# Three transformer blocks with streamed weights and several kinds of attention

A Trainium2 kernel in raw Bass, and a series of changes to it. Each change is traced through the code, then its result is given.

The SP engine streams weight chunks of 2048 fp32 values per partition through `ring`, which has eight slots. Three `landed` semaphores count arrivals, and the PE raises `c.used` once for each chunk it has finished. The PE multiplies and transposes into the eight banks of `ps`, and ScalarE and VectorE move the results to SBUF. Each compute engine is a `Lane` with one semaphore that counts its steps; `v` and `s` wait for their own engine's last step and for the tokens they are given, and `fence` makes PE, ScalarE and VectorE wait for each other. The program is built twice, so that `plan` supplies the steps per loop iteration that turn the waits inside `loop` into expressions of the index.

## The inputs

The reference program's inputs, by name, type and shape:

~~~text
x: float32 [1, 256, 1024]
norm_gain: float32 [2, 1024]
final_gain: float32 [1024]
rel_bias: float32 [32, 8]
w_in_even: float32 [1, 1024, 2832]
gla_w_up: float32 [1, 16, 256]
gla_b_up: float32 [1, 256]
gla_norm_gain: float32 [1, 128]
swa_sinks: float32 [1, 8]
w_out_even: float32 [1, 1024, 1024]
w_in_odd: float32 [1, 1024, 2560]
w_out_odd: float32 [1, 1024, 1024]
p_2: float32 [2, 1, 256, 256]
positions_2: int32 [1, 256]
ln_mix_2: float32 [2, 1024]
ln_ffn_2: float32 [2, 1024]
ln_ple_2: float32 [2, 1024]
a_w_in_2: float32 [1, 1024, 3072]
a_lambda_2: float32 [1, 4, 64]
a_subln_2: float32 [1, 128]
a_conv_w_2: float32 [1, 512, 3]
a_w_out_2: float32 [1, 1024, 1024]
ffn_w1_2: float32 [1, 1024, 2816]
ffn_w3_2: float32 [1, 1024, 2816]
ffn_w2_2: float32 [1, 2816, 1024]
c_w_in_2: float32 [1, 1024, 2048]
c_ln_g_2: float32 [1, 1024]
c_ln_b_2: float32 [1, 1024]
c_w_s_2: float32 [1, 8, 128, 128]
c_b_s_2: float32 [1, 8, 128]
c_w_out_2: float32 [1, 1024, 1024]
router_w_2: float32 [1, 1024, 8]
moe_w1_2: float32 [1, 8, 1024, 2816]
moe_w3_2: float32 [1, 8, 1024, 2816]
moe_w2_2: float32 [1, 8, 2816, 1024]
ple_gate_2: float32 [2, 1024, 1024]
ple_proj_2: float32 [2, 256, 1024]
final_norm_2: float32 [1024]
meta_tokens_3: float32 [16, 1024]
attn_norm_g_3: float32 [1, 1024]
w_in_3: float32 [1, 1024, 2536]
mla_q_norm_g_3: float32 [1, 256]
w_uq_3: float32 [1, 256, 768]
mla_kv_norm_g_3: float32 [1, 128]
w_ukv_3: float32 [1, 128, 1024]
w_o_3: float32 [1, 1024, 1024]
ffn_norm_g_3: float32 [1, 1024]
w_gate_3: float32 [1, 1024, 2816]
w_up_3: float32 [1, 1024, 2816]
w_down_3: float32 [1, 2816, 1024]
final_norm_g_3: float32 [1024]
~~~

## The kernel

This version passes the check below. Parts that the changes do not touch are left out, as marked.

~~~python
from contextlib import contextmanager
import concourse.bass as bass
from concourse import mybir
F32 = mybir.dt.float32
I32 = mybir.dt.int32
U32 = mybir.dt.uint32
ALU = mybir.AluOpType
ACT = mybir.ActivationFunctionType
AX_X = mybir.AxisListType.X
ENG = mybir.EngineType
ds = bass.ds
P = 128
D = 1024
KT = D // P
SEQ = 256
NT = SEQ // P
META = 16
KEYS3 = META + SEQ
CHUNK = 2048
CW = CHUNK // KT
RING = 8
LAND = 3
FF = 2816
FG = FF // (2 * P)
NEXP = 8
TOPK3 = 64
NEG = -1.0e30
TAKEN = -3.0e38
PI = 3.141592653589793
N_IN1, N_OUT, N_ODD, N_IN2, N_CIN, N_IN3 = 12, 4, 10, 12, 8, 10
FFN_CHUNKS = 3 * FG
CONSTS = {}
# ... lines 33 to 38 left out
N_CONST = _at
COLS = {}
# ... lines 41 to 46 left out
N_COLS = _at
ROWS = {}
# ... lines 49 to 53 left out
N_ROWS = _at
class Lane:
    def __init__(self, name, eng, sem):
        self.name, self.e, self.sem = name, eng, sem
        self.n = 0
        self.turn = 0
        self.seen = {}
    def now(self):
        return (self.sem, self.turn + self.n if self.n else 0)
    def did(self, ins):
        ins.then_inc(self.sem, 1)
        self.n += 1
        return self.now()
    def wait(self, *tokens):
        for token in tokens:
            if token is None:
                continue
            sem, value = token
            if type(value) is int:
                if value <= self.seen.get(sem.num, 0):
                    continue
                self.seen[sem.num] = value
            self.e.wait_ge(sem, value)
class Core:
    def __init__(self, nc, plan):
        self.nc, self.plan = nc, plan
        self.T = Lane("pe", nc.tensor, nc.alloc_semaphore("pe_steps"))
        self.A = Lane("act", nc.scalar, nc.alloc_semaphore("act_steps"))
        self.V = Lane("dve", nc.vector, nc.alloc_semaphore("dve_steps"))
        self.G = Lane("pool", nc.gpsimd, nc.alloc_semaphore("pool_steps"))
        self.landed = [nc.alloc_semaphore(f"chunk_landed{k}") for k in range(LAND)]
        self.used = nc.alloc_semaphore("chunk_used")
        self.chunk = 0
        self.loops = 0
    def buf(self, name, shape, dtype=F32):
        return self.nc.alloc_sbuf_tensor(name, shape, dtype)
    @contextmanager
    def loop(self, n, lanes):
        self.loops += 1
        me = self.loops
        start = {lane.name: lane.n for lane in lanes}
        per = {lane.name: self.plan.get((me, lane.name), 0) for lane in lanes}
        kind = {"pe": ENG.PE, "act": ENG.Activation, "dve": ENG.DVE, "pool": ENG.Pool}
        with self.nc.Fori(0, n, engines=tuple(kind[lane.name] for lane in lanes)) as i:
            before = {lane.name: lane.turn for lane in lanes}
            for lane in lanes:
                lane.turn = lane.turn + i * per[lane.name]
            def label(name, lane):
                self.plan[me, name] = (lane.n - start[lane.name],)
            def prev(name, lane):
                offset = self.plan.get((me, name), (0,))[0]
                return (lane.sem, lane.turn + (start[lane.name] + offset - per[lane.name]))
            yield i, label, prev
            for lane in lanes:
                steps = lane.n - start[lane.name]
                self.plan[me, lane.name] = steps
                lane.turn = before[lane.name]
                lane.n = start[lane.name] + n * steps
def stream_weights(c, stream, ring):
    sp = c.nc.sync
    n = stream.shape[0]
    body = RING * LAND
    landed_by = sp.alloc_register("sp_landed_by")
    freed_by = sp.alloc_register("sp_freed_by")
    def load(static, turn):
        in_loop = type(turn) is not int
        if in_loop:
            sp.reg_add(freed_by, freed_by, 1)
            if static % LAND == 0:
                sp.reg_add(landed_by, landed_by, 16)
        if in_loop or static >= RING:
            sp.wait_ge(c.used, freed_by if in_loop else static - RING + 1)
        if in_loop or static >= LAND:
            sp.wait_ge(c.landed[static % LAND], landed_by if in_loop else 16 * (static // LAND))
        sp.dma_start(ring[:, static % RING, :], stream[turn * body + static]).then_inc(c.landed[static % LAND], 16)
    first = min(body, n)
    for k in range(first):
        load(k, 0)
    turns = (n - first) // body
    if turns:
        sp.reg_mov(freed_by, first - RING)
        sp.reg_mov(landed_by, 16 * (first // LAND - 1))
        with c.nc.Fori(0, turns, engines=(ENG.SP,)) as r:
            for k in range(body):
                load(first + k, r)
    for k in range(first + turns * body, n):
        load(k, 0)
class Model:
    def __init__(self, c, args):
        nc = c.nc
        self.c, self.a = c, args
        self.T, self.A, self.V, self.G = c.T, c.A, c.V, c.G
        self.ring = c.buf("ring", [P, RING, CHUNK])
        self.consts = c.buf("consts", [P, N_CONST])
        self.cols = c.buf("cols", [P, N_COLS])
        self.rows = c.buf("rows", [P, N_ROWS])
        self.h = c.buf("h", [P, NT + 1, D])
        self.xT = c.buf("xT", [P, KT, KEYS3])
        self.proj = c.buf("proj", [P, 7680])
        self.mix = c.buf("mix", [P, NT, D])
        self.work = c.buf("work", [P, 9216])
        self.logit = c.buf("logit", [P, 2, NT, KEYS3])
        self.probT = c.buf("probT", [P, 2, NT * NT, P])
        self.probM = c.buf("probM", [META, 2, NT, P])
        self.small = c.buf("small", [P, 256])
        self.ps = nc.alloc_psum_tensor("ps", [P, 8, 512], F32)
        self.s_param = nc.alloc_semaphore("params_landed")
        self.params = 0
    def const(self, name, rows=P):
        at, width = CONSTS[name]
        return self.consts[0:rows, at:at + width]
    def col(self, name, k):
        at, _ = COLS[name]
        return self.cols[:, at + k:at + k + 1]
    def row(self, name):
        at, width = ROWS[name]
        return self.rows[:, at:at + width]
    def load(self, dst, src):
        self.A.e.dma_start(dst, src).then_inc(self.s_param, 16)
        self.params += 1
        return (self.s_param, 16 * self.params)
    def fence(self):
        lanes = (self.T, self.A, self.V)
        marks = [lane.now() for lane in lanes if lane.n] + [(self.c.used, self.c.chunk)] * (self.c.chunk > 0)
        for lane in lanes:
            lane.wait(*marks)
    def v(self, make, *after):
        self.V.wait(self.V.now() if self.V.n else None, *after)
        return self.V.did(make(self.V.e))
    def s(self, make, *after):
        self.A.wait(self.A.now() if self.A.n else None, *after)
        return self.A.did(make(self.A.e))
    def rsqrt(self, out, var, scratch, ready):
        root = self.s(lambda e: e.activation(out, var, ACT.Sqrt), ready)
        self.v(lambda e: e.reciprocal(out, out), root)
        self.v(lambda e: e.tensor_tensor(scratch, out, out, ALU.mult))
        self.v(lambda e: e.tensor_tensor(scratch, scratch, var, ALU.mult))
        self.v(lambda e: e.tensor_scalar(scratch, scratch, -0.5, 1.5, ALU.mult, ALU.add))
        return self.v(lambda e: e.tensor_tensor(out, out, scratch, ALU.mult))
    def rms_scale(self, src, tiles, width, ready, eps=1e-6):
        ss, r, tmp = self.small[:, 0:3], self.small[:, 4:7], self.small[:, 8:11]
        if any(rows < P for rows in tiles):
            self.v(lambda e: e.memset(ss, 1.0), ready)
        for t, rows in enumerate(tiles):
            scr = self.work[0:rows, 8192:8192 + width]
            done = self.s(lambda e: e.activation(scr, src(t, rows), ACT.Square,
                                                 accum_out=ss[0:rows, t:t + 1]), ready, self.V.now())
        n = len(tiles)
        done = self.v(lambda e: e.tensor_scalar(ss[:, 0:n], ss[:, 0:n], 1.0 / width, eps, ALU.mult, ALU.add), done)
        self.rsqrt(r[:, 0:n], ss[:, 0:n], tmp[:, 0:n], done)
        return r
    def turn(self, src, tiles, k_tiles, dst, ready, gain=None):
        T, A, V = self.T, self.A, self.V
        ident = self.const("ident")
        freed = [None] * 4
        T.wait(ready, A.now(), V.now())
        width = sum(tiles)
        step = 2 if width <= 256 else 1
        for b, k0 in enumerate(range(0, k_tiles, step)):
            ks = list(range(k0, min(k0 + step, k_tiles)))
            bank = b % 4
            T.wait(freed[bank])
            for n, k in enumerate(ks):
                at = 0
                for t, rows in enumerate(tiles):
                    ins = T.e.transpose(self.ps[0:P, bank, n * width + at:n * width + at + rows],
                                        src(t, rows, k), ident[0:rows, 0:rows])
                    at += rows
            turned = T.did(ins)
            got = self.ps[:, bank, 0:len(ks) * width].rearrange("p (k w) -> p k w", w=width)
            out = dst[:, k0:k0 + len(ks), 0:width]
            if gain is None:
                A.wait(turned)
                done = A.did(A.e.copy(out, got))
            else:
                at, _ = COLS[gain]
                g = self.cols[:, at + k0:at + k0 + len(ks)].unsqueeze(2).to_broadcast([P, len(ks), width])
                V.wait(turned)
                done = V.did(V.e.tensor_tensor(out, got, g, ALU.mult))
            freed[bank] = done
        return done
    def norm_to_xT(self, src, tiles, width, gain, dst, ready):
        r = self.rms_scale(src, tiles, width, ready)
        hn = self.work[:, 0:3 * D].rearrange("p (t d) -> p t d", t=3)
        for t, rows in enumerate(tiles):
            normed = self.v(lambda e: e.tensor_scalar(hn[0:rows, t, 0:width], src(t, rows), r[0:rows, t:t + 1],
                                                      None, ALU.mult))
        return self.turn(lambda t, rows, k: hn[0:rows, t, k * P:(k + 1) * P], tiles, width // P, dst,
                         normed, gain)
    def final_norm(self, gain, ready):
        r = self.rms_scale(lambda t, rows: self.h[0:rows, t, :], [P] * NT, D, ready)
        for t in range(NT):
            done = self.v(lambda e: e.scalar_tensor_tensor(self.h[:, t, :], self.h[:, t, :], r[:, t:t + 1],
                                                           self.row(gain), ALU.mult, ALU.mult))
        return done
    def chunk_at(self, k, static):
        if type(k) is int:
            return lambda lo, n: self.ring[:, k % RING, lo:lo + n]
        flat = self.ring[:, :, :].rearrange("p r c -> p (r c)")
        slot = self.T.e.snap((k % RING) * CHUNK)
        return lambda lo, n: flat[:, ds(slot + lo, n)]
    def wait_chunk(self, static, k):
        turns = (k - static) // LAND if type(k) is not int else 0
        value = (static // LAND + 1) * 16
        if type(k) is not int:
            value = self.loop_turn * 16 + value
        self.T.wait((self.c.landed[static % LAND], value))
    def linear(self, n_chunks, tiles, evac, ready, k_tiles=KT, width=CW, xT=None):
        c, T = self.c, self.T
# ... lines 263 to 265 left out
        last = {}
        def one(j, first, k, number):
            self.wait_chunk(first, k)
            at = self.chunk_at(k, first)
            for t, rows in enumerate(tiles):
                out = self.ps[0:rows, j, t * width:(t + 1) * width] if t < NT else \
                    self.ps[0:rows, 3 + j, 0:width]
                for kt in range(k_tiles):
                    ins = T.e.matmul(out, xT[:, kt, t * P:t * P + rows], at(kt * width, width),
                                     start=(kt == 0), stop=(kt == k_tiles - 1))
            ins.then_inc(c.used, 1)
            products = (c.used, k + 1)
            return evac(j, number, products)
# ... lines 279 to 299 left out
    def to(self, dst, func=None):
        self.evac_lane = self.A
        A = self.A
        def evac(j, number, products, meta=True):
            A.wait(products)
            cols = ds(number * CW, CW) if type(number) is not int else slice(number * CW, (number + 1) * CW)
            got = self.ps[:, j, :].rearrange("p (t w) -> p t w", t=NT)
            if func is None:
                ins = A.e.copy(dst[:, 0:NT, cols], got)
            else:
                ins = A.e.activation(dst[:, 0:NT, cols], got, func)
            done = A.did(ins)
            if self.with_meta:
                done = A.did(A.e.copy(dst[0:META, NT, cols], self.ps[0:META, 3 + j, 0:CW]))
            return done
        return evac
    with_meta = False
    def add_to_h(self):
        self.evac_lane = self.V
        V = self.V
        def evac(j, number, products):
            V.wait(products)
            cols = ds(number * CW, CW) if type(number) is not int else slice(number * CW, (number + 1) * CW)
            got = self.ps[:, j, :].rearrange("p (t w) -> p t w", t=NT)
            return V.did(V.e.tensor_tensor(self.h[:, 0:NT, cols], self.h[:, 0:NT, cols], got, ALU.add))
        return evac
    def swiglu(self, groups, ready, gates=None):
# ... lines 327 to 334 left out
        hidden = self.ps[:, 4:6, :].rearrange("p f (t m w) -> p f t m w", t=NT, m=2)
        def up(f, static, k):
            self.wait_chunk(static, k)
            at = self.chunk_at(k, static)
            for t in range(NT):
                for kt in range(KT):
                    ins = T.e.matmul(ps[:, 4 + f, t * CW:(t + 1) * CW], self.xT[:, kt, t * P:(t + 1) * P],
                                     at(kt * CW, CW), start=(kt == 0), stop=(kt == KT - 1))
            ins.then_inc(c.used, 1)
            return (c.used, k + 1)
        def activate(f, products, group, turned):
            A.wait(products, V.now())
            s = A.did(A.e.activation(silu[:, f, :, :], hidden[:, f, :, 0, :], ACT.Silu))
            V.wait(s, turned)
            if gates is None:
                return V.did(V.e.tensor_tensor(act[:, f, :, :], hidden[:, f, :, 1, :], silu[:, f, :, :], ALU.mult))
            for t in range(NT):
                g = gates[:, t, group:group + 1] if type(group) is int else gates[:, t, ds(group, 1)]
                done = V.did(V.e.scalar_tensor_tensor(act[:, f, t, :], hidden[:, f, t, 1, :], g,
                                                      silu[:, f, t, :], ALU.mult, ALU.mult))
            return done
        def transpose(f, acted, left):
            T.wait(acted, left)
            for t in range(NT):
                ins = T.e.transpose(ps[:, 6 + f, t * P:(t + 1) * P], act[:, f, t, :], ident)
            turned = T.did(ins)
            A.wait(turned)
            return turned, A.did(A.e.copy(actT[:, f, :, :], ps[:, 6 + f, 0:SEQ].rearrange("p (t w) -> p t w", t=NT)))
        def down(f, copied, at):
            T.wait(copied)
            for t in range(NT):
                for half in range(2):
                    ins = T.e.matmul(ps[:, 2 * t + half, :], actT[:, f, t, :], at(f * D + half * 512, 512),
                                     start=False, stop=False, skip_group_check=True)
            return ins
        zero = self.small[0:1, 64:192]
        zeros = self.logit[0:1, 0, :, :].rearrange("p a b -> p (a b)")[:, 0:512]
        V.did(V.e.memset(zero, 0.0))
        zeroed = V.did(V.e.memset(zeros, 0.0))
        T.wait(zeroed)
        for b in range(4):
            T.e.matmul(ps[:, b, :], zero, zeros, start=True, stop=False, skip_group_check=True)
        h0 = up(0, c0, c0)
        activate(0, h0, 0, None)
        h1 = up(1, c0 + 1, c0 + 1)
        activate(1, h1, 0, None)
        with c.loop(groups - 1, (T, A, V)) as (i, label, prev):
            self.loop_turn = i
            base = c0 + 2
            acted = V.now()
            k = i * 3 + base
            group = i + 1
            w2 = None
            for f in range(2):
                T.wait(prev(f"act{f}", V))
                products = up(f, base + f, k + f)
                turned, copied = transpose(f, acted, A.now())
                activate(f, products, group, turned)
                label(f"act{f}", V)
                if w2 is None:
                    self.wait_chunk(base + 2, k + 2)
                    w2 = self.chunk_at(k + 2, base + 2)
                ins = down(f, copied, w2)
            ins.then_inc(c.used, 1)
        last = c0 + 3 * groups - 1
        for f in range(2):
            turned, copied = transpose(f, V.now(), A.now())
            if f == 0:
                self.wait_chunk(last, last)
            ins = down(f, copied, self.chunk_at(last, last))
        for b in range(4):
            ins2 = T.e.matmul(ps[:, b, :], zero, zeros, start=False, stop=True, skip_group_check=True)
        ins2.then_inc(c.used, 1)
        c.chunk = c0 + 3 * groups
        V.wait((c.used, c.chunk))
        for t in range(NT):
            done = V.did(V.e.tensor_tensor(self.h[:, t, :], self.h[:, t, :],
                                           ps[:, 2 * t:2 * t + 2, :].rearrange("p b w -> p (b w)"), ALU.add))
        return done
    def attend(self, heads, dh, nk, q, k, values, blocks, scale, bias, out, dv, ready, sink=None):
# ... lines 415 to 421 left out
        self.fence()
        soft, scored, turned, spread, outed, weighed = {}, {}, {}, {}, {}, {}
        def scores(h):
            L = self.logit[:, h % 2, :, 0:nk]
# ... lines 426 to 428 left out
            s = T.did(ins)
            V.wait(s, turned.get(h - 2), *ready)
            scored[h] = V.did(V.e.scalar_tensor_tensor(L, ps[:, 2 * (h % 2):2 * (h % 2) + 2, 0:nk], scale,
                                                       bias(h), ALU.mult, ALU.add))
            V.wait(scored[h])
            top = V.did(V.e.tensor_reduce(nmax[:, h, :], L, AX_X, ALU.max, negate=True))
            if sink is not None:
                V.wait(top)
                V.did(V.e.tensor_scalar(extra[:, h, :], nmax[:, h, :], -1.0, sink(h), ALU.mult, ALU.max))
# ... lines 438 to 446 left out
        def transpose(h):
            L = self.logit[:, h % 2, :, :]
            bank = 4 + 2 * (h % 2)
            T.wait(soft[h], spread.get(h - 2), outed.get(h - 2))
            for t in range(NT):
                for n, b in enumerate(whole):
                    col = blocks[b][0]
                    ins = T.e.transpose(ps[:, bank, (t * NT + n) * P:(t * NT + n + 1) * P],
                                        L[:, t, col:col + P], ident)
                for b, (col, rows) in enumerate(blocks):
                    if rows < P:
                        ins = T.e.transpose(ps[0:rows, bank + 1, t * P:(t + 1) * P],
                                            L[:, t, col:col + rows], ident)
            turned[h] = T.did(ins)
            A.wait(turned[h], weighed.get(h - 2))
            done = A.did(A.e.copy(self.probT[:, h % 2, :, :].rearrange("p b w -> p (b w)"), ps[:, bank, :]))
            if len(blocks) > len(whole):
                done = A.did(A.e.copy(self.probM[:, h % 2, :, :].rearrange("p b w -> p (b w)"),
                                      ps[0:META, bank + 1, 0:NT * P]))
            spread[h] = done
        def weigh(h):
            bank = 5 + 2 * (h % 2)
            T.wait(spread[h])
            for t in range(NT):
                for b, (col, rows) in enumerate(blocks):
                    left = self.probT[:, h % 2, t * NT + whole.index(b), :] if rows == P else \
                        self.probM[:, h % 2, t, :]
                    ins = T.e.matmul(ps[:, bank, 256 + t * dv:256 + (t + 1) * dv], left, values(h, b),
                                     start=(b == 0), stop=(b == len(blocks) - 1))
            weighed[h] = T.did(ins)
            if sink is not None:
                V.wait(soft[h])
                V.did(V.e.tensor_tensor(total[:, h, :], total[:, h, :], extra[:, h, :], ALU.add))
                V.wait(V.now())
            V.wait(soft[h])
            V.did(V.e.reciprocal(total[:, h, :], total[:, h, :]))
            V.wait(V.now(), weighed[h])
            got = ps[:, bank, 256:256 + NT * dv].rearrange("p (t w) -> p t w", t=NT)
            outed[h] = V.did(V.e.tensor_tensor(out(h), got, total[:, h, :].unsqueeze(2).to_broadcast([P, NT, dv]),
                                               ALU.mult))
        for s in range(heads + 2):
            if s < heads:
                scores(s)
            if 0 <= s - 1 < heads:
                transpose(s - 1)
            if s >= 2:
                weigh(s - 2)
        return self.V.now()
    def turn_heads(self, jobs, ready):
        T, A, V = self.T, self.A, self.V
        ident = self.const("ident")
        freed = [None] * 4
        T.wait(*ready, A.now(), V.now())
        for n, (sources, dst) in enumerate(jobs):
            bank = n % 4
            T.wait(freed[bank])
            at = 0
            for src, rows in sources:
                width = src.shape[-1]
                ins = T.e.transpose(self.ps[0:width, bank, at:at + rows], src, ident[0:rows, 0:rows])
                at += rows
            done = T.did(ins)
            lane = A if n % 2 else V
            lane.wait(done)
            got = self.ps[0:width, bank, 0:at]
            freed[bank] = A.did(A.e.copy(dst, got)) if lane is A else V.did(V.e.tensor_copy(dst, got))
        return A.now(), V.now()
    def product(self, k_tiles, cols, tiles, xT, evac):
        c, T = self.c, self.T
        self.fence()
        k = c.chunk
        self.wait_chunk(k, k)
        at = self.chunk_at(k, k)
        for n in range(cols // CW):
            for t, rows in enumerate(tiles):
                out = self.ps[0:rows, n, t * CW:(t + 1) * CW] if t < NT else self.ps[0:rows, 4 + n, 0:CW]
                for kt in range(k_tiles):
                    ins = T.e.matmul(out, xT[:, kt, t * P:t * P + rows], at(kt * cols + n * CW, CW),
                                     start=(kt == 0), stop=(kt == k_tiles - 1))
            if n < cols // CW - 1:
                done = evac(n, T.did(ins))
        ins.then_inc(c.used, 1)
        c.chunk += 1
        return evac(cols // CW - 1, (c.used, c.chunk))
    def set_up(self):
        a, c = self.a, self.c
        self.load(self.consts[:, :], a["consts"])
        self.load(self.cols[:, :], a["cols"])
        self.load(self.h[:, 0:NT, :], a["x"].rearrange("b (t p) d -> p (b t) d", p=P))
        self.load(self.rows[:, :], a["rows"].to_broadcast([P, N_ROWS]))
        self.load(self.h[0:META, NT, :], a["meta_tokens_3"])
        self.load(self.work[0:33, 0:1024], a["buckets"])
        rel = self.small[0:33, 192:200]
        masked = self.V.did(self.V.e.memset(rel, NEG))
        self.A.wait(masked)
        return self.load(self.small[0:32, 192:200], a["rel_bias"])
    def bias_vectors(self, ready):
        T, A = self.T, self.A
# ... lines 545 to 557 left out
    def bias_tiles(self, kind, dst):
        T, A, V = self.T, self.A, self.V
        shifted = self.mix[:, :, :].rearrange("p t d -> p (t d)")
        for t in range(NT):
# ... lines 562 to 569 left out
            for b in range(4):
                lane = A if b % 2 else V
                lane.wait(made)
                out = dst[:, t, 2 * b:2 * b + 2, :].rearrange("p h k -> p (h k)")
                if lane is A:
# ... lines 575 to 578 left out
    def head_rms(self, buf, heads, gain, factor, ready):
# ... lines 580 to 587 left out
        self.rsqrt(r, ss, tmp, ms)
        rb = r.rearrange("p (t h) -> p t h", t=NT).unsqueeze(3).to_broadcast([P, NT, heads, P])
        self.v(lambda e: e.tensor_tensor(view, view, rb, ALU.mult))
        for t in range(NT):
            gb = self.row(gain).unsqueeze(1).to_broadcast([P, heads, P])
            done = self.v(lambda e: e.scalar_tensor_tensor(view[:, t], view[:, t], factor, gb, ALU.mult, ALU.mult))
        return done
    def gla(self, pr):
        T, A, V, ps, w = self.T, self.A, self.V, self.ps, self.work
        H = 4
        def area(at, *shape):
            n = 1
            for s in shape:
                n *= s
            names = "abc"[:len(shape)]
            spec = " ".join(names)
            v = w[:, at:at + n]
            return v if len(shape) == 1 else v.rearrange(f"p ({spec}) -> p {spec}", **dict(zip(names, shape)))
        qeT, keT = area(0, H, SEQ), area(1024, H, SEQ)
        kd = area(2048, NT, 256)
        g = area(2560, NT, 256)
        t1, t2, t3 = area(3072, NT, 256), area(3584, NT, 256), area(4096, NT, 256)
        qe, ke = area(4608, NT, 256), area(5120, NT, 256)
        state = area(5632, 3, H * P)
        up, downT = w[0:17, 7168:7424], w[0:17, 7424:7680]
        attT = w[:, 7680:8704].rearrange("p (h t c) -> p h t c", h=H, t=NT)
        decay = w[0:64, 8704:8720]
        self.fence()
        up_loaded = self.load(up, self.a["gla_up"])
        ones = V.did(V.e.memset(downT, 1.0))
        zeroed = V.did(V.e.memset(attT, 0.0))
        A.wait(ones)
        V.wait(ones)
        d = self.turn_heads([([(pr[:, t, 2816:2832], P) for t in range(NT)], downT[0:16, :])], ())
        T.wait(*d, up_loaded)
        for t in range(NT):
            ins = T.e.matmul(ps[:, 4, t * 256:(t + 1) * 256], downT[:, t * P:(t + 1) * P], up, start=True, stop=True)
        z_made = T.did(ins)
        z = ps[:, 4, :].rearrange("p (t w) -> p t w", t=NT)
        read = self.s(lambda e: e.activation(t1, z, ACT.Abs), z_made)
        self.v(lambda e: e.tensor_scalar(g, z, 0.0, None, ALU.min), read)
        self.s(lambda e: e.activation(t1, t1, ACT.Exp, scale=-1.0))
        logged = self.s(lambda e: e.activation(t1, t1, ACT.Ln, bias=1.0))
        self.v(lambda e: e.tensor_tensor(g, g, t1, ALU.subtract), logged)
        gated = self.v(lambda e: e.tensor_scalar(g, g, 1.0 / 16.0, None, ALU.mult))
        T.wait(gated)
        for t in range(NT):
            T.e.matmul(ps[:, 5, t * 256:(t + 1) * 256], self.const("tri"), g[:, t, :], start=True, stop=True)
            T.e.matmul(ps[:, 6, t * 256:(t + 1) * 256], self.const("same"), g[:, t, :], start=True, stop=True)
            for h in range(H):
                ins = T.e.matmul(ps[0:64, 7, (h * NT + t) * 2:(h * NT + t) * 2 + 2],
                                 g[:, t, h * 64:(h + 1) * 64], self.const("half"), start=True, stop=True)
        summed = T.did(ins)
        b = ps[:, 5, :].rearrange("p (t w) -> p t w", t=NT)
        b_last = ps[:, 6, :].rearrange("p (t w) -> p t w", t=NT)
        self.s(lambda e: e.copy(t3, b), summed)
        self.s(lambda e: e.activation(t1, b, ACT.Exp))
        self.s(lambda e: e.activation(t2, b, ACT.Exp, scale=-1.0))
        exps = self.s(lambda e: e.activation(decay, ps[0:64, 7, 0:16], ACT.Exp))
        self.v(lambda e: e.scalar_tensor_tensor(qe, pr[:, :, 0:256], 64 ** -0.5, t1, ALU.mult, ALU.mult), exps)
        self.v(lambda e: e.tensor_tensor(ke, pr[:, :, 256:512], t2, ALU.mult))
        left = self.v(lambda e: e.tensor_tensor(t3, b_last, t3, ALU.subtract))
# ... lines 650 to 663 left out
        V.wait(scored, zeroed)
        mask = self.const("tri").bitcast(U32).unsqueeze(1).to_broadcast([P, NT, P])
        for h in range(H):
            kept = V.did(V.e.copy_predicated(attT[:, h], mask, ps[:, h, 0:256].rearrange("p (t c) -> p t c", t=NT)))
# ... lines 668 to 699 left out
    def gate_and_turn(self, cols, gates, ready):
        lo, hi = cols
        s = self.s(lambda e: e.activation(gates, gates, ACT.Silu), ready)
        return self.v(lambda e: e.tensor_tensor(self.mix[:, :, lo:hi], self.mix[:, :, lo:hi], gates, ALU.mult), s)
    def mix_to_xT(self, ready, tiles_k=KT):
        return self.turn(lambda t, rows, k: self.mix[0:rows, t, k * P:(k + 1) * P], [P] * NT, tiles_k,
                         self.xT, ready)
    def h_tile(self, t, rows):
        return self.h[0:rows, t, :]
# ... lines 709 to 760 left out
    def bias_scratch_wait(self):
        pass
    def save_mix(self):
        aside = self.work[:, 8192:9216].rearrange("p (t c) -> p t c", t=NT)
        return self.v(lambda e: e.tensor_copy(aside, self.mix[:, :, 0:512]))
    def restore_mix(self, saved):
        aside = self.work[:, 8192:9216].rearrange("p (t c) -> p t c", t=NT)
        self.v(lambda e: e.tensor_copy(self.mix[:, :, 0:512], aside), saved)
# ... lines 769 to 860 left out
    def ple(self, layer):
        V = self.V
# ... lines 863 to 872 left out
        def evac(n, products):
            got = self.ps[:, n, :].rearrange("p (t w) -> p t w", t=NT)
            cols = slice(n * CW, (n + 1) * CW)
            self.v(lambda e: e.tensor_tensor(tmp[:, n], got, gate[:, :, cols], ALU.mult), products)
            return self.v(lambda e: e.tensor_tensor(self.h[:, 0:NT, cols], self.h[:, 0:NT, cols], tmp[:, n], ALU.add))
# ... lines 878 to 974 left out
    def rope3(self, x, heads, half, rows, t, name, scratch):
        cos = self.const(f"cos{half}").rearrange("p (t f) -> p t f", t=NT + 1)[0:rows, t]
        sin = self.const(f"sin{half}").rearrange("p (t f) -> p t f", t=NT + 1)[0:rows, t]
        cb = cos.unsqueeze(1).to_broadcast([rows, heads, half])
        sb = sin.unsqueeze(1).to_broadcast([rows, heads, half])
        return self.rope(x[:, :, 0:half], x[:, :, half:2 * half], cb, sb, (heads, half), scratch, None)
    def key_columns(self, dst, sources):
        return ([(sources(NT)[0:META], META)] + [(sources(t), P) for t in range(NT)], dst)
    def block3(self, ready):
# ... lines 984 to 994 left out
        cqT = w[:, 0:512].rearrange("p (k s) -> p k s", k=2)
        ckvT = w[:, 512:512 + KEYS3].rearrange("p (k s) -> p k s", k=1)
        kv = w[:, 784:784 + 3072].rearrange("p (t c) -> p t c", t=3)
        qT = w[:, 3856:5904].rearrange("p (h s) -> p h s", h=8)
        kT = w[:, 5904:8080].rearrange("p (h s) -> p h s", h=8)
        q = self.xT[:, :, :].rearrange("p k s -> p (k s)")[:, 0:1536].rearrange("p (t c) -> p t c", t=NT)
        self.norm_small(pr, 0, 256, two, "q3", cqT)
        self.norm_small(pr, 256, P, three, "kv3", ckvT)
        def to_q(n, products):
            cols = slice(n * CW, (n + 1) * CW)
            return self.s(lambda e: e.copy(q[:, :, cols], self.ps[:, n, :].rearrange("p (t w) -> p t w", t=NT)),
                          products)
        def to_kv(n, products):
            cols = slice(n * CW, (n + 1) * CW)
            self.s(lambda e: e.copy(kv[:, 0:NT, cols], self.ps[:, n, :].rearrange("p (t w) -> p t w", t=NT)),
                   products)
            return self.s(lambda e: e.copy(kv[0:META, NT, cols], self.ps[0:META, 4 + n, 0:CW]))
        self.product(2, 768, two, cqT, to_q)
        self.product(1, D, three, ckvT, to_kv)
# ... lines 1014 to 1017 left out
        for t, rows in enumerate(three):
            self.rope3(pr[0:rows, t, 384:416].unsqueeze(1), 1, 16, rows, t, "kr", scratch)
            self.rope3(pr[0:rows, t, 928:1440].rearrange("p (h d) -> p h d", h=8), 8, 32, rows, t, "ks", scratch)
            self.rope3(pr[0:rows, t, 2464:2528].unsqueeze(1), 1, 32, rows, t, "ki", scratch)
            if rows == P:
                self.rope3(pr[0:rows, t, 416:928].rearrange("p (h d) -> p h d", h=8), 8, 32, rows, t, "qs", scratch)
                self.rope3(pr[0:rows, t, 1952:2464].rearrange("p (h d) -> p h d", h=8), 8, 32, rows, t, "qi", scratch)
        self.fence()
        jobs = []
        for h in range(0, 8, 2):
            jobs.append(([(q[:, t, (h + u) * 96:(h + u + 1) * 96], P) for u in range(2) for t in range(NT)],
                         qT[0:96, h:h + 2, :].rearrange("p h s -> p (h s)")))
        for h in range(8):
            jobs.append(self.key_columns(kT[0:64, h, :], lambda t: kv[:, t, h * P:h * P + 64]))
        self.turn_heads(jobs, ())
        T.wait(A.now(), V.now())
        at = 0
        for t, rows in ((NT, META), (0, P), (1, P)):
            ins = T.e.transpose(self.ps[0:32, 4, at:at + rows], pr[0:rows, t, 384:416], self.const("ident")[0:rows, 0:rows])
            at += rows
        turned = T.did(ins)
        self.s(lambda e: e.copy(kT[64:96, :, :], self.ps[0:32, 4, 0:KEYS3].unsqueeze(1).to_broadcast([32, 8, KEYS3])),
               turned)
        causal = self.const("causal3").rearrange("p (t k) -> p t k", t=NT)
        self.attend(8, 96, KEYS3, lambda h, t: qT[0:96, h, t * P:(t + 1) * P], lambda h: kT[0:96, h, :],
                    lambda h, b: kv[0:blocks[b][1], tile_of[b], h * P + 64:(h + 1) * P],
                    blocks, 96 ** -0.5, lambda h: causal, lambda h: self.mix[:, :, h * 64:(h + 1) * 64], 64,
                    (A.now(), V.now()))
        self.fence()
        kiT = w[:, 0:KEYS3]
        score = w[:, 272:816].rearrange("p (t k) -> p t k", t=NT)
        keep = w[:, 816:1360].rearrange("p (t k) -> p t k", t=NT)
        relu = w[:, 1360:1904].rearrange("p (t k) -> p t k", t=NT)
        qiT = w[:, 1904:3952].rearrange("p (h s) -> p h s", h=8)
        qsT = w[:, 3952:6000].rearrange("p (h s) -> p h s", h=8)
        ksT = w[:, 6000:8176].rearrange("p (h s) -> p h s", h=8)
        jobs = [self.key_columns(kiT[0:64, :], lambda t: pr[:, t, 2464:2528])]
        for base, dst in ((1952, qiT), (416, qsT)):
            for h in range(0, 8, 2):
                jobs.append(([(pr[:, t, base + (h + u) * 64:base + (h + u + 1) * 64], P) for u in range(2)
                              for t in range(NT)], dst[0:64, h:h + 2, :].rearrange("p h s -> p (h s)")))
        for h in range(8):
            jobs.append(self.key_columns(ksT[0:64, h, :], lambda t: pr[:, t, 928 + h * 64:928 + (h + 1) * 64]))
        self.turn_heads(jobs, ())
        self.index_scores(pr, qiT, kiT, score, relu)
        self.choose(score, relu, keep, causal)
        self.attend(8, 64, KEYS3, lambda h, t: qsT[0:64, h, t * P:(t + 1) * P], lambda h: ksT[0:64, h, :],
                    lambda h, b: pr[0:blocks[b][1], tile_of[b], 1440 + h * 64:1440 + (h + 1) * 64],
                    blocks, 64 ** -0.5, lambda h: keep, lambda h: self.mix[:, :, 512 + h * 64:512 + (h + 1) * 64], 64,
# ... lines 1067 to 1074 left out
    def norm_small(self, pr, lo, width, tiles, gain, dst):
        r = self.rms_scale(lambda t, rows: pr[0:rows, t, lo:lo + width], tiles, width, None)
        hn = self.mix[:, :, :].rearrange("p t d -> p (t d)")[:, 0:768].rearrange("p (t c) -> p t c", t=3)
        for t, rows in enumerate(tiles):
            normed = self.v(lambda e: e.tensor_scalar(hn[0:rows, t, 0:width], pr[0:rows, t, lo:lo + width],
                                                      r[0:rows, t:t + 1], None, ALU.mult))
        self.turn(lambda t, rows, k: hn[0:rows, t, k * P:(k + 1) * P], tiles, width // P, dst, normed, gain)
        self.fence()
    def index_scores(self, pr, qiT, kiT, score, relu):
# ... lines 1084 to 1099 left out
    def choose(self, score, left, keep, causal):
        best = self.small[:, 80:96].rearrange("p (t e) -> p t e", t=NT)
        self.v(lambda e: e.tensor_tensor(left, score, causal, ALU.add))
        for _ in range(TOPK3 // 8):
            for t in range(NT):
                self.v(lambda e: e.max(best[:, t, :], left[:, t, :]))
                self.v(lambda e: e.match_replace(left[:, t, :], best[:, t, :], left[:, t, :], TAKEN))
        self.v(lambda e: e.tensor_scalar(keep, left, TAKEN, None, ALU.is_equal))
        self.v(lambda e: e.tensor_scalar(keep, keep, -NEG, NEG, ALU.mult, ALU.add))
        self.v(lambda e: e.tensor_tensor(keep, keep, causal, ALU.add))
        self.fence()
def three_blocks(nc, args, out, plan, blocks=(1, 2, 3)):
    c = Core(nc, plan)
    m = Model(c, args)
    m.u = nc.dram_tensor("bias_vectors", [2, 8, 512], F32).ap()
# ... lines 1115 to 1117 left out
    for lane in lanes:
        lane.wait(ready)
    m.bias_vectors(ready)
    m.fence()
# ... lines 1122 to 1128 left out
    s_out = nc.alloc_semaphore("out_stored")
# ... lines 1130 to 1137 left out
    def put(name, value):
        at, width = CONSTS[name]
        k[:, at:at + width] = value.reshape(P, width)
# ... lines 1141 to 1170 left out
    def wide(a):
        n = -(-a.shape[1] // CW)
        full = np.zeros((D, n * CW), a.dtype)
        full[:, :a.shape[1]] = a
        return full.reshape(KT, P, n, CW).transpose(2, 1, 0, 3).reshape(n, P, CHUNK)
    def tall(a):
        k = a.shape[0] // P
        full = np.zeros((P, CHUNK), a.dtype)
        full[:, :k * a.shape[1]] = a.reshape(k, P, -1).transpose(1, 0, 2).reshape(P, -1)
        return full[None]
# ... lines 1181 to 1211 left out
    def put(name, a, width):
        at = COLS[name][0]
        cols[:, at:at + width] = a.reshape(width, P).T
# ... lines 1215 to 1228 left out
def build(nc_of, arrays, blocks=(1, 2, 3)):
    plan = {}
    for _ in range(2):
        nc = nc_of()
        args = {name: nc.dram_tensor(f"in_{name}", a.shape, mybir.dt.from_np(a.dtype), kind="ExternalInput").ap()
                for name, a in arrays.items()}
        out = nc.dram_tensor("out_0", (1, SEQ, D), F32, kind="ExternalOutput").ap()
        three_blocks(nc, args, out, plan, blocks)
    return nc
def host_arrays(inputs, blocks=(1, 2, 3)):
    import numpy as np
    w = {name: np.asarray(a) for name, a in inputs.items()}
    parts, cuts = weight_stream(w)
    parts = [p for b in blocks for p in parts[cuts[b - 1]:cuts[b]]]
    consts, buckets = shape_constants()
    arrays = {"stream": np.concatenate(parts), "consts": consts, "buckets": buckets, **small_arrays(w)}
    arrays["positions"] = w["positions_2"].reshape(NT, P).T
    for name in ("x", "rel_bias", "p_2", "router_w_2", "meta_tokens_3"):
        arrays[name] = np.ascontiguousarray(w[name])
    return {name: np.ascontiguousarray(a) for name, a in arrays.items()}
def kernel(**inputs):
    import concourse.bacc as bacc
    from concourse.bass_utils import run_bass_kernel_spmd
    arrays = host_arrays(inputs)
    nc = build(lambda: bacc.Bacc("TRN2", target_bir_lowering=False, num_devices=1), arrays)
    result = run_bass_kernel_spmd(nc, [{f"in_{name}": a for name, a in arrays.items()}], core_ids=[0])
    return result.results[0]["out_0"]
~~~

## The check

Each version is built for the chip and then run in the instruction-level simulator with its race detector on. The run must end, and the outputs must be finite and agree with the reference within bounds. A version can fail by a data race (a PSUM bank conflict among them), a semaphore race, a deadlock, NaN or inf, wrong values, a read of memory that it has not written, or a refusal by the build. The simulator fills memory that was never written with NaN and refuses most reads of bytes that still belong to an earlier tile.

## Change 1, to the kernel above

~~~diff
--- before.py
+++ after.py
@@ -624,8 +624,8 @@
             ins = T.e.matmul(ps[:, 4, t * 256:(t + 1) * 256], downT[:, t * P:(t + 1) * P], up, start=True, stop=True)
         z_made = T.did(ins)
         z = ps[:, 4, :].rearrange("p (t w) -> p t w", t=NT)
-        read = self.s(lambda e: e.activation(t1, z, ACT.Abs), z_made)
-        self.v(lambda e: e.tensor_scalar(g, z, 0.0, None, ALU.min), read)
+        self.v(lambda e: e.tensor_scalar(g, z, 0.0, None, ALU.min), z_made)
+        self.s(lambda e: e.activation(t1, z, ACT.Abs), z_made)
         self.s(lambda e: e.activation(t1, t1, ACT.Exp, scale=-1.0))
         logged = self.s(lambda e: e.activation(t1, t1, ACT.Ln, bias=1.0))
         self.v(lambda e: e.tensor_tensor(g, g, t1, ALU.subtract), logged)
~~~

The change issues VectorE's minimum of `z` into `g` before ScalarE's `Abs` of `z` into `t1`, and makes each wait on `z_made` where the minimum used to wait on the `Abs`. Two things are to be checked: whether the two engines' reads of bank 4 of `ps` are kept apart in time, and whether the subtraction into `g` follows both the minimum and the last write of `t1`.

`z` is `ps[:, 4, :]`: 512 fp32 columns on 128 partitions, so all 2048 bytes of bank 4 in every quadrant. The minimum reads it on VectorE, the `Abs` on ScalarE. `self.v` waits for VectorE's own last step and `z_made`; `self.s` waits for ScalarE's own last step and `z_made`. The token that the minimum returns is dropped, so the `Abs` has no wait for it, and the minimum has none for the `Abs`. Once the PE has counted `z_made`, both engines may stream bank 4 together. The Trainium skill's page on PSUM states that two engines on one bank and quadrant collide, read against read included, with no arbitration.

The subtraction waits for `self.V.now()`, which is the minimum's step, and for `logged`. The `Ln` behind `logged` waits through `self.A.now()` for the `Exp`, and the `Exp` for the `Abs`. So `g` and `t1` are complete by then. The unordered pair is the two reads of bank 4, and either read can return corrupted data.

Verdict: it fails with a data race.

Result: the version failed with a data race.

~~~text
PsumBankConflict: PSUM bank conflict (core 0): Activation READ(ps) and the earlier DVE READ(ps) both use PSUM bank 4, partitions 0-31, and nothing orders them: the earlier instruction is DVE instruction #17 and engine Activation is only synchronized with DVE instructions through #16. Two engines may not access one 2048-byte PSUM bank within the same 32-partition quadrant at the same time, reads included and whether or not their bytes overlap (here partitions 0-127 on DVE and 0-127 on Activation): the bank is one single-ported RAM per partition and the hardware does not arbitrate. On trn2 the NEFF runs to completion and NRT reports TRAINIUM_NC_ERROR_TYPE_PSUM_COLLISION (NRT_EXEC_COMPLETED_WITH_ERR, code 1004), a colliding read can return corrupted data and a colliding Activation or DVE write is mostly dropped; measured for every pairing of a PE write, an Activation read or write and a DVE read or write in one block, clean across quadrants and across banks. Order the two with a semaphore wait, or put them on different banks. (neuron-cc's scheduler fences such pairs, in a pass concourse does not run; Tile serializes the accesses to each PSUM bank.)
[cut]
~~~

## Change 2, to the kernel above

~~~diff
--- before.py
+++ after.py
@@ -113,26 +113,23 @@
     sp = c.nc.sync
     n = stream.shape[0]
     body = RING * LAND
-    landed_by = sp.alloc_register("sp_landed_by")
-    freed_by = sp.alloc_register("sp_freed_by")
     def load(static, turn):
         in_loop = type(turn) is not int
+        landed = turn * (16 * (body // LAND)) + 16 * (static // LAND)
+        freed = turn * body + (static - RING + 1)
+        chunk = turn * body + static
         if in_loop:
-            sp.reg_add(freed_by, freed_by, 1)
-            if static % LAND == 0:
-                sp.reg_add(landed_by, landed_by, 16)
+            landed, freed, chunk = sp.snap(landed), sp.snap(freed), sp.snap(chunk)
+        if in_loop or static >= LAND:
+            sp.wait_ge(c.landed[static % LAND], landed)
         if in_loop or static >= RING:
-            sp.wait_ge(c.used, freed_by if in_loop else static - RING + 1)
-        if in_loop or static >= LAND:
-            sp.wait_ge(c.landed[static % LAND], landed_by if in_loop else 16 * (static // LAND))
-        sp.dma_start(ring[:, static % RING, :], stream[turn * body + static]).then_inc(c.landed[static % LAND], 16)
+            sp.wait_ge(c.used, freed)
+        sp.dma_start(ring[:, static % RING, :], stream[chunk]).then_inc(c.landed[static % LAND], 16)
     first = min(body, n)
     for k in range(first):
         load(k, 0)
     turns = (n - first) // body
     if turns:
-        sp.reg_mov(freed_by, first - RING)
-        sp.reg_mov(landed_by, 16 * (first // LAND - 1))
         with c.nc.Fori(0, turns, engines=(ENG.SP,)) as r:
             for k in range(body):
                 load(first + k, r)
~~~

The change replaces the running registers `landed_by` and `freed_by` in `stream_weights` with values computed from `turn` and snapped in each loop step, and waits on `c.landed` before `c.used`. Two things are to be checked: whether `landed`, `freed` and `chunk` equal the earlier counts on every turn, and whether the values snapped across the unrolled 24-step body fit in the registers of the SP engine.

`body` is 8 × 3 = 24, and `turns` is nonzero only when `first` is 24, so `static` in the loop runs from 24 to 47. `landed_by` started at 16 × 7 = 112 and rose by 16 whenever `static % LAND` was 0: 128 at step 24, then 128 more per turn. The new `landed` is 128 × `turn` + 16 × (`static` // 3), also 128 at step 24. `freed_by` started at 16 and rose by 1 per step; `freed` is 24 × `turn` + `static` - 7, also 17 first and 24 more per turn. `chunk` is the old index. Both waits still precede `dma_start`, and both counts only rise, so their order is free.

Each `load` snaps three values, 72 in the body, yet each is used by one instruction of the same call. Three snapped values and `r` are therefore live together. Before, `landed_by`, `freed_by`, `r` and the index of `stream` were, which is also four. The peak is unchanged and the body fits.

Verdict: it passes the check.

Result: the version passed the check.

## Change 3, on top of change 2

~~~diff
--- before.py
+++ after.py
@@ -119,11 +119,11 @@
         freed = turn * body + (static - RING + 1)
         chunk = turn * body + static
         if in_loop:
-            landed, freed, chunk = sp.snap(landed), sp.snap(freed), sp.snap(chunk)
+            landed = sp.snap(landed)
+        if in_loop or static >= RING:
+            sp.wait_ge(c.used, freed)
         if in_loop or static >= LAND:
             sp.wait_ge(c.landed[static % LAND], landed)
-        if in_loop or static >= RING:
-            sp.wait_ge(c.used, freed)
         sp.dma_start(ring[:, static % RING, :], stream[chunk]).then_inc(c.landed[static % LAND], 16)
     first = min(body, n)
     for k in range(first):
~~~

The change keeps the snap of `landed` in `stream_weights`, uses `freed` and `chunk` as plain expressions, and waits on `c.used` before `c.landed`. Two things are to be checked: whether the registers that the 24-step loop body needs fit on the SP engine, and whether every `dma_start` in the loop waits for the `c.used` count that frees its slot of `ring`.

`landed` is the one value still snapped, 24 times in the body, and each is read by one `wait_ge` of its own call. `freed` serves one wait and `chunk` one `dma_start`; each is a multiple of `r` plus a constant and is needed only for that instruction. The version it starts from held three snapped values beside `r` when it came to its first wait. The need has shrunk, so the body fits; `r` is constant within an iteration, so the later evaluation gives the same numbers.

Take chunk n = 24 × `turn` + `static`. Since 24 is a multiple of 8, `static % RING` is n % 8, and the slot last held chunk n - 8. `one`, `up`, `product` and `swiglu`'s down step raise `c.used` by 1 on a chunk's last matmul, or for `swiglu`'s last chunk on a closing matmul after it, and the Trainium skill's TensorE page says matmuls complete in program order. Chunk n - 8 is thus released at count n - 7, and `freed` is `turn * body + (static - RING + 1)`, the same n - 7. In the loop that wait is unconditional and stands before `dma_start`.

Verdict: it passes the check.

Result: the version passed the check.

## Change 4, to the kernel above

~~~diff
--- before.py
+++ after.py
@@ -1036,8 +1036,13 @@
             ins = T.e.transpose(self.ps[0:32, 4, at:at + rows], pr[0:rows, t, 384:416], self.const("ident")[0:rows, 0:rows])
             at += rows
         turned = T.did(ins)
-        self.s(lambda e: e.copy(kT[64:96, :, :], self.ps[0:32, 4, 0:KEYS3].unsqueeze(1).to_broadcast([32, 8, KEYS3])),
-               turned)
+        for h in range(8):
+            lane = A if h % 2 else V
+            lane.wait(turned)
+            if lane is A:
+                A.did(A.e.copy(kT[64:96, h, :], self.ps[0:32, 4, 0:KEYS3]))
+            else:
+                V.did(V.e.tensor_copy(kT[64:96, h, :], self.ps[0:32, 4, 0:KEYS3]))
         causal = self.const("causal3").rearrange("p (t k) -> p t k", t=NT)
         self.attend(8, 96, KEYS3, lambda h, t: qT[0:96, h, t * P:(t + 1) * P], lambda h: kT[0:96, h, :],
                     lambda h, b: kv[0:blocks[b][1], tile_of[b], h * P + 64:(h + 1) * P],
~~~

The change splits the broadcast copy into `kT[64:96]` into eight copies, one per head, alternating between VectorE and ScalarE, each waiting for `turned`. Two things are to be checked: whether the reads of bank 4 of `ps` by the two engines are kept from overlapping in time, and whether the PE in `attend` waits for the copies of both lanes before it reads `kT`.

`turned` is the PE step that ends three transposes into `ps[0:32, 4, 0:KEYS3]`, 272 columns of bank 4 in one 32-partition quadrant. Heads 0, 2, 4 and 6 are copied by VectorE, heads 1, 3, 5 and 7 by ScalarE, and all eight read those columns. The only wait in the loop is `lane.wait(turned)`, a PE count, and on a lane's later turns `Lane.wait` skips it as already seen. No copy waits for a step of the other lane. Once `turned` is reached, VectorE's four reads and ScalarE's four run side by side on bank 4. The Trainium skill's PSUM page counts read against read on one bank and quadrant as a collision, although the bytes written in `kT` are disjoint per head.

Every copy is counted by `A.did` or `V.did`. `attend` calls `self.fence()`, where the PE waits for `now()` of both lanes, hence for the last copy of each, before `scores` uses `kT`. That place is ordered; the race lies between the two lanes' reads of bank 4, which can put wrong values into `kT`.

Verdict: it fails with a data race.

Result: the version failed with a data race.

~~~text
PsumBankConflict: PSUM bank conflict (core 0): Activation READ(ps) and the earlier DVE READ(ps) both use PSUM bank 4, partitions 0-31, and nothing orders them: the earlier instruction is DVE instruction #949 and engine Activation is only synchronized with DVE instructions through #945. Two engines may not access one 2048-byte PSUM bank within the same 32-partition quadrant at the same time, reads included and whether or not their bytes overlap (here partitions 0-31 on DVE and 0-31 on Activation): the bank is one single-ported RAM per partition and the hardware does not arbitrate. On trn2 the NEFF runs to completion and NRT reports TRAINIUM_NC_ERROR_TYPE_PSUM_COLLISION (NRT_EXEC_COMPLETED_WITH_ERR, code 1004), a colliding read can return corrupted data and a colliding Activation or DVE write is mostly dropped; measured for every pairing of a PE write, an Activation read or write and a DVE read or write in one block, clean across quadrants and across banks. Order the two with a semaphore wait, or put them on different banks. (neuron-cc's scheduler fences such pairs, in a pass concourse does not run; Tile serializes the accesses to each PSUM bank.)
[cut]
~~~
